# Splitting the evacuation of the transposed, normalised input between the Scalar and Vector engines, with new semaphores for the two halves

A Trainium2 kernel in raw Bass, reviewed for correctness before it was run.

## The reference

~~~python
import math
import jax, jax.numpy as jnp
from jax import lax
import numpy as np
D_MODEL = 1024
BATCH = 1
SEQ = 128
DEPTH = 1
DEC_BATCH = 1
DEC_SEQ = 1024
PAST_LEN = 128
GRID_W = 64
D_MIX = D_MODEL
D_POOL = D_MIX // 2
D_LRU = D_MIX - D_POOL
D_IN = D_POOL + 2 * D_LRU
POOL_WINDOWS = (2, 4, 8, 16)
N_POOL_GROUPS = len(POOL_WINDOWS)
POOL_GROUP_W = D_POOL // N_POOL_GROUPS
N_LRU_HEADS = 8
LRU_HEAD_DIM = D_LRU // N_LRU_HEADS
CONV_W = 4
CONV_LEFT = CONV_W // 2
LRU_C = 8.0
N_EXPERTS = 16
EC_FACTOR = 2
D_EXPERT = 1024
N_MOD = 6
EPS = 1e-6
kernel_name = "hybrid_pool_rglru_ec_diffusion_step"
def _rmsnorm(x, g):
    xf = x.astype(jnp.float32)
    y = xf * lax.rsqrt(jnp.mean(xf * xf, axis=-1, keepdims=True) + EPS)
    return (y * g.astype(jnp.float32)).astype(x.dtype)
def _window_mean(u, w, axis):
    u0 = jnp.moveaxis(u, axis, 0)
    L = u0.shape[0]
    uf = u0.astype(jnp.float32)
    cs = jnp.concatenate([jnp.zeros_like(uf[:1]), jnp.cumsum(uf, axis=0)], axis=0)
    t = jnp.arange(L)
    lo = jnp.clip(t - w // 2, 0, L)
    hi = jnp.clip(t + (w - w // 2), 0, L)
    cnt = (hi - lo).astype(jnp.float32).reshape((L,) + (1,) * (u0.ndim - 1))
    m = (cs[hi] - cs[lo]) / cnt
    return jnp.moveaxis(m.astype(u.dtype), 0, axis)
def _pool_mixer(u, rows, w_pool, pool_scale):
    B, L, _ = u.shape
    ug = u.reshape(B, L, N_POOL_GROUPS, POOL_GROUP_W)
    outs = []
    for g, w in enumerate(POOL_WINDOWS):
        x_g = ug[:, :, g, :]
        if rows is None:
            m = _window_mean(x_g, w, 1)
        else:
            grid = x_g.reshape(B, rows, GRID_W, POOL_GROUP_W)
            m = _window_mean(_window_mean(grid, w, 2), w, 1).reshape(B, L, POOL_GROUP_W)
        outs.append(m - x_g)
    d = jnp.stack(outs, axis=2)
    y = jnp.einsum('blgc,gcd->blgd', d, w_pool).reshape(B, L, D_POOL)
    return y * pool_scale
def _conv_centred(x, w_conv, b_conv):
    L = x.shape[1]
    xp = jnp.pad(x, ((0, 0), (CONV_LEFT, CONV_W - 1 - CONV_LEFT), (0, 0)))
    y = b_conv
    for k in range(CONV_W):
        y = y + w_conv[k] * xp[:, k:k + L, :]
    return y
def _lin_combine(e1, e2):
    a1, b1 = e1
    a2, b2 = e2
    return a1 * a2, a2 * b1 + b2
def _rglru(xc, w_a, b_a, w_x, b_x, lam, h0, reverse):
    B, L, C = xc.shape
    xh = xc.reshape(B, L, N_LRU_HEADS, LRU_HEAD_DIM)
    r = jax.nn.sigmoid(jnp.einsum('blhi,hij->blhj', xh, w_a) + b_a).reshape(B, L, C)
    i = jax.nn.sigmoid(jnp.einsum('blhi,hij->blhj', xh, w_x) + b_x).reshape(B, L, C)
    log_a = -LRU_C * r.astype(jnp.float32) * jax.nn.softplus(-lam.astype(jnp.float32))
    a = jnp.exp(log_a)
    mult = jnp.sqrt(jnp.maximum(-jnp.expm1(2.0 * log_a), 0.0))
    b = mult * (i * xc).astype(jnp.float32)
    A, Bc = lax.associative_scan(_lin_combine, (a, b), axis=1, reverse=reverse)
    return A * h0.astype(jnp.float32)[:, None, :] + Bc
def _ec_moe(h, w_router, w_exp_gate, w_exp_up, w_exp_down):
    B, L, D = h.shape
    N = B * L
    flat = h.reshape(N, D)
    aff = jax.nn.softmax(jnp.einsum('nd,de->ne', flat, w_router).astype(jnp.float32), axis=-1)
    cap = EC_FACTOR * N // N_EXPERTS
    g, idx = lax.top_k(aff.T, cap)
    xs = flat[idx]
    hid = jax.nn.silu(jnp.einsum('ecd,edf->ecf', xs, w_exp_gate)) * jnp.einsum('ecd,edf->ecf', xs, w_exp_up)
    out = jnp.einsum('ecf,efd->ecd', hid, w_exp_down) * g[..., None].astype(h.dtype)
    y = jnp.zeros((N, D), h.dtype).at[idx.reshape(-1)].add(out.reshape(-1, D))
    return y.reshape(B, L, D)
def _layer(x, mod, h0, rows, p, want_state):
    shift1, scale1, gate1, shift2, scale2, gate2 = jnp.split(mod, N_MOD, axis=-1)
    hn = _rmsnorm(x, p['g_norm_mix']) * (1 + scale1) + shift1
    proj = jnp.einsum('bld,dk->blk', hn, p['w_in'])
    u_pool = proj[..., :D_POOL]
    u_lru = proj[..., D_POOL:D_POOL + D_LRU]
    u_gate = proj[..., D_POOL + D_LRU:]
    y_pool = _pool_mixer(u_pool, rows, p['w_pool'], p['pool_scale'])
    xc = _conv_centred(u_lru, p['w_conv'], p['b_conv'])
    hf = _rglru(xc, p['w_gate_a'][0], p['b_gate_a'][0], p['w_gate_x'][0], p['b_gate_x'][0], p['lru_lambda'][0], h0[:, 0], False)
    hb = _rglru(xc, p['w_gate_a'][1], p['b_gate_a'][1], p['w_gate_x'][1], p['b_gate_x'][1], p['lru_lambda'][1], h0[:, 1], True)
    y_lru = jax.nn.gelu(u_gate) * (hf + hb).astype(x.dtype)
    mix = jnp.einsum('blk,kd->bld', jnp.concatenate([y_pool, y_lru], axis=-1), p['w_out'])
    x = x + gate1 * mix
    hn2 = _rmsnorm(x, p['g_norm_ffn']) * (1 + scale2) + shift2
    x = x + gate2 * _ec_moe(hn2, p['w_router'], p['w_exp_gate'], p['w_exp_up'], p['w_exp_down'])
    if want_state:
        st = jnp.stack([hf[:, -1], hb[:, 0]], axis=1).astype(x.dtype)
        return x, st
    return x, None
def setup_inputs(seed: int = 0) -> dict:
    key = jax.random.key(seed)
    ks = jax.random.split(key, 32)
    f32 = jnp.float32
    nrm = lambda k, shape, s: jax.random.normal(k, shape, f32) * s
    u = jax.random.uniform(ks[20], (DEPTH, 2, D_LRU), f32, 0.9, 0.999)
    sig = u ** (1.0 / LRU_C)
    lam = jnp.log(sig) - jnp.log1p(-sig)
    return {
        'x_prompt': nrm(ks[0], (BATCH, SEQ, D_MODEL), 1.0),
        'x_sample': nrm(ks[1], (DEC_BATCH, DEC_SEQ, D_MODEL), 1.0),
        'state_rglru': nrm(ks[2], (DEC_BATCH, DEPTH, 2, D_LRU), 0.5),
        'c': nrm(ks[3], (DEC_BATCH, D_MODEL), 1.0),
        'c_ctx': nrm(ks[4], (D_MODEL,), 1.0),
        'w_mod': nrm(ks[5], (DEPTH, D_MODEL, N_MOD * D_MODEL), 0.5 * D_MODEL ** -0.5),
        'b_mod': nrm(ks[6], (DEPTH, N_MOD * D_MODEL), 0.01),
        'g_norm_mix': 1.0 + nrm(ks[7], (DEPTH, D_MODEL), 0.02),
        'g_norm_ffn': 1.0 + nrm(ks[8], (DEPTH, D_MODEL), 0.02),
        'w_in': nrm(ks[9], (DEPTH, D_MODEL, D_IN), D_MODEL ** -0.5),
        'w_pool': nrm(ks[10], (DEPTH, N_POOL_GROUPS, POOL_GROUP_W, POOL_GROUP_W), POOL_GROUP_W ** -0.5),
        'pool_scale': 0.5 + nrm(ks[11], (DEPTH, D_POOL), 0.1),
        'w_conv': nrm(ks[12], (DEPTH, CONV_W, D_LRU), CONV_W ** -0.5),
        'b_conv': nrm(ks[13], (DEPTH, D_LRU), 0.01),
        'w_gate_a': nrm(ks[14], (DEPTH, 2, N_LRU_HEADS, LRU_HEAD_DIM, LRU_HEAD_DIM), LRU_HEAD_DIM ** -0.5),
        'b_gate_a': nrm(ks[15], (DEPTH, 2, N_LRU_HEADS, LRU_HEAD_DIM), 0.01),
        'w_gate_x': nrm(ks[16], (DEPTH, 2, N_LRU_HEADS, LRU_HEAD_DIM, LRU_HEAD_DIM), LRU_HEAD_DIM ** -0.5),
        'b_gate_x': nrm(ks[17], (DEPTH, 2, N_LRU_HEADS, LRU_HEAD_DIM), 0.01),
        'lru_lambda': lam,
        'w_out': nrm(ks[18], (DEPTH, D_MIX, D_MODEL), D_MIX ** -0.5),
        'w_router': nrm(ks[19], (DEPTH, D_MODEL, N_EXPERTS), D_MODEL ** -0.5),
        'w_exp_gate': nrm(ks[21], (DEPTH, N_EXPERTS, D_MODEL, D_EXPERT), D_MODEL ** -0.5),
        'w_exp_up': nrm(ks[22], (DEPTH, N_EXPERTS, D_MODEL, D_EXPERT), D_MODEL ** -0.5),
        'w_exp_down': nrm(ks[23], (DEPTH, N_EXPERTS, D_EXPERT, D_MODEL), D_EXPERT ** -0.5),
        'g_final': 1.0 + nrm(ks[24], (D_MODEL,), 0.02),
    }
def reference(x_prompt, x_sample, state_rglru, c, c_ctx, w_mod, b_mod, g_norm_mix, g_norm_ffn, w_in, w_pool, pool_scale, w_conv, b_conv, w_gate_a, b_gate_a, w_gate_x, b_gate_x, lru_lambda, w_out, w_router, w_exp_gate, w_exp_up, w_exp_down, g_final):
    B = x_prompt.shape[0]
    rows = x_sample.shape[1] // GRID_W
    h0_ctx = jnp.zeros((B, 2, D_LRU), x_prompt.dtype)
    xp = x_prompt
    xs = x_sample
    states = []
    for l in range(DEPTH):
        p = {
            'g_norm_mix': g_norm_mix[l], 'g_norm_ffn': g_norm_ffn[l], 'w_in': w_in[l],
            'w_pool': w_pool[l], 'pool_scale': pool_scale[l], 'w_conv': w_conv[l], 'b_conv': b_conv[l],
            'w_gate_a': w_gate_a[l], 'b_gate_a': b_gate_a[l], 'w_gate_x': w_gate_x[l], 'b_gate_x': b_gate_x[l],
            'lru_lambda': lru_lambda[l], 'w_out': w_out[l], 'w_router': w_router[l],
            'w_exp_gate': w_exp_gate[l], 'w_exp_up': w_exp_up[l], 'w_exp_down': w_exp_down[l],
        }
        mod_ctx = (jnp.einsum('d,dk->k', jax.nn.silu(c_ctx), w_mod[l]) + b_mod[l])[None, None, :]
        mod_lat = (jnp.einsum('bd,dk->bk', jax.nn.silu(c), w_mod[l]) + b_mod[l])[:, None, :]
        xp, st = _layer(xp, mod_ctx, h0_ctx, None, p, True)
        xs, _ = _layer(xs, mod_lat, state_rglru[:, l], rows, p, False)
        states.append(st)
    y_prompt = _rmsnorm(xp, g_final)
    y_sample = _rmsnorm(xs, g_final)
    new_state_rglru = jnp.stack(states, axis=1)
    return (y_prompt, y_sample, new_state_rglru)
_drawn_inputs = setup_inputs
def setup_inputs(seed=0):
    import zlib
    import numpy as np
    out = dict(_drawn_inputs(seed))
    spreads = {}
    factors = {'state_rglru': 2.879,
     'g_norm_mix': 5.114,
     'g_norm_ffn': 8.0,
     'pool_scale': 2.851,
     'b_gate_a': 8.0,
     'b_gate_x': 8.0,
     'g_final': 2.857}
    for name, (base, spread) in spreads.items():
        noise = np.random.default_rng([zlib.crc32(name.encode()), seed]).standard_normal(out[name].shape)
        drawn = base * np.exp(spread * noise) if base else spread * noise
        out[name] = __import__('jax').numpy.asarray(drawn.astype(out[name].dtype))
    for name, factor in factors.items():
        out[name] = (out[name] * factor).astype(out[name].dtype)
    return out
~~~

## The kernel before

This version passed the check below.

Parts that the change does not touch are left out, as marked.

~~~python
from contextlib import ExitStack
import numpy as np
import concourse.bass as bass
from concourse import mybir
D = 1024
P = 128
KC = D // P
N_LAT, N_CTX = 1024, 128
T = N_LAT + N_CTX
NT = T // P
CTX_TILE = NT - 1
SEG = T // 3
GRID_W, GRID_H = 64, N_LAT // 64
PAD = 8
PW = GRID_W + 2 * PAD
PH = GRID_H + 2 * PAD
NG = 4
LC = 4
CONV_W = 4
NE, CAP_L, CAP_C = 16, 128, 16
CAP = CAP_L + CAP_C
EPS = 1e-6
UW = 256
UN = KC * UW
RAW = 6
TILES_A = 4
SPLIT = 4
UPE = 12
ROWS = {}
# ... lines 30 to 37 left out
def hybrid_step_kernel(nc, x_prompt, x_sample, state_rglru, c, c_ctx, w_mod, b_mod, g_norm_mix, g_norm_ffn,
# ... lines 39 to 42 left out
    ACT = mybir.ActivationFunctionType
    ALU = mybir.AluOpType
    AX = mybir.AxisListType
# ... lines 46 to 53 left out
    JOB = {j: n for n, j in enumerate(j for j in order if j[0] != "M")}
    NJOBS = len(JOB)
    POOL_ORDER = (3, 2, 1, 0)
    IN_CHUNK = {"P": 0, "L": 4, "E": 8}
# ... lines 58 to 66 left out
    UNIT = {u: n for n, u in enumerate(units)}
# ... lines 68 to 73 left out
    h_rows = nc.dram_tensor("h_rows", [T, D], f32).ap()
    y_rows = nc.dram_tensor("y_rows", [T, D], f32).ap()
    ctx = ExitStack()
    phase1, phase2, moe = ExitStack(), ExitStack(), ExitStack()
    def sb(name, shape, dt=f32, stack=ctx):
        return stack.enter_context(nc.sbuf_tensor(name, shape, dt))
    def sem(name):
        return ctx.enter_context(nc.semaphore(name))
    with ctx:
        ps = ctx.enter_context(nc.psum_tensor("ps", [P, 8, 512], f32))
# ... lines 84 to 135 left out
        UL, UC = 2, N_LAT + 5
# ... lines 137 to 145 left out
        NI = GRID_W + GRID_H + N_CTX
# ... lines 147 to 159 left out
        aff_c = sb("aff_c", [NE, N_CTX], stack=phase2)
        aff_w = [sb(f"aff_w{i}", [NE, max(TILES_A * P, N_LAT - TILES_A * P)], stack=phase2) for i in range(2)]
        top_a, top_ai, top_af = sb("top_a", [NE, CAP_L], stack=phase2), sb("top_ai", [NE, CAP_L], u32, stack=phase2), sb("top_af", [NE, CAP_L], stack=phase2)
        top_b, top_bi = sb("top_b", [NE, CAP_L], stack=phase2), sb("top_bi", [NE, CAP_L], u32, stack=phase2)
# ... lines 164 to 171 left out
        x_c = sb("x_c", [CAP_C, D], stack=moe)
        xt = sb("xt", [P, KC, 2, CAP], f32r, stack=moe)
        gate_f = sb("gate_f", [P, 2, 2, CAP], stack=moe)
        gate_s = sb("gate_s", [P, 2, 2, CAP], stack=moe)
        up_f = sb("up_f", [P, 2, CAP], stack=moe)
        hid_f = sb("hid_f", [P, 2, 2, CAP], stack=moe)
        hid = sb("hid", [P, KC, 2, CAP], f32r, stack=moe)
        down, down_c = sb("down", [P, KC, CAP_L], stack=moe), sb("down_c", [P, KC, CAP_C], stack=moe)
        o_l = sb("o_l", [CAP_L, D], stack=moe)
        o_c = sb("o_c", [CAP_C, D], stack=moe)
        o_part = sb("o_part", [P, P], stack=moe)
        junk2 = sb("junk2", [P, D], stack=moe)
        g_fin = sb("g_fin", [P, D], stack=moe)
        moe.close()
        loaded = [sem(f"unit_loaded_{i}") for i in range(RAW)]
        rows_loaded, ident_loaded = sem("rows_loaded"), sem("ident_loaded")
        x_loaded = [sem(f"x_loaded_{t}") for t in range(NT)]
        small_loaded = sem("small_loaded")
        res_loaded = [sem(f"res_loaded_{i}") for i in range(2)]
        ones_ready = sem("ones_ready")
        vecs_turned, vecs_ready, silu_ready = sem("vecs_turned"), sem("vecs_ready"), sem("silu_ready")
        mods_done, mod1_ready, mod2_ready = sem("mods_done"), sem("mod1_ready"), sem("mod2_ready")
        mod_rows_ready, mod1_turned, part_ready = sem("mod_rows_ready"), sem("mod1_turned"), sem("part_ready")
        half_ready, sq_ready, rstd_ready, xn_ready = sem("half_ready"), sem("sq_ready"), sem("rstd_ready"), sem("xn_ready")
        job_done, job_read = sem("job_done"), sem("job_read")
        lam_act, lam_dve, rate_ready = sem("lam_act"), sem("lam_dve"), sem("rate_ready")
        pads_ready, up_ready, conv_done = sem("pads_ready"), sem("up_ready"), sem("conv_done")
        decay_ready, scan_done, gelu_used = sem("decay_ready"), sem("scan_done"), sem("gelu_used")
        box_ready, pooled = sem("box_ready"), sem("pooled")
        diag_ready, rows_spread, rows_kept = sem("diag_ready"), sem("rows_spread"), sem("rows_kept")
        state_turned, state_kept, state_stored = sem("state_turned"), sem("state_kept"), sem("state_stored")
        act_step, dve_step, pool_step = sem("act_step"), sem("dve_step"), sem("pool_step")
        w_out_hi, w_out_lo, y_out_hi, y_out_lo = (sem("w_out_hi"), sem("w_out_lo"), sem("y_out_hi"), sem("y_out_lo"))
        mix_done, mix_read, x1_ready = sem("mix_done"), sem("mix_read"), sem("x1_ready")
        sq2_ready, rstd2_ready, xn2_ready, hn2_ready = sem("sq2_ready"), sem("rstd2_ready"), sem("xn2_ready"), sem("hn2_ready")
        h_stored = [sem(f"h_stored_{i}") for i in range(2)]
        y_stored = [sem(f"y_stored_{i}") for i in range(2)]
        hn2_turned, hn2_t_ready, logits_done = sem("hn2_turned"), sem("hn2_t_ready"), sem("logits_done")
        max_ready, exp_ready, probs_ready = sem("max_ready"), sem("exp_ready"), sem("probs_ready")
        probs_turned, aff_ready = sem("probs_turned"), sem("aff_ready")
        top_ready, top_turned, routed = sem("top_ready"), sem("top_turned"), sem("routed")
        gi_ready, gathered, x_turned, xt_hi, xt_lo = (sem("gather_index_ready"), sem("gathered"), sem("x_turned"),
                                                      sem("xt_hi"), sem("xt_lo"))
        xt_c_hi, xt_c_lo = sem("xt_c_hi"), sem("xt_c_lo")
        hi_done, lo_done, unit_done = sem("hi_done"), sem("lo_done"), sem("unit_done")
        psum_read, silu_done, mul_done = sem("psum_read"), sem("silu_done"), sem("mul_done")
        hid_hi, hid_lo = sem("hid_hi"), sem("hid_lo")
        rows_turned, out_scaled, scattered = sem("rows_turned"), sem("out_scaled"), sem("scattered")
        rows_copied, parts_spread = sem("rows_copied"), sem("parts_spread")
# ... lines 221 to 228 left out
        SMALL = 16 * 12
        END_STEP = 8
        def tile(s):
            return slice(TILES[s] * P, (TILES[s] + 1) * P)
        LAG = 3
# ... lines 234 to 236 left out
        def stream(t):
            return 1 if t == CTX_TILE else 0
        def unit_source(kind, u):
            w = {"mod": w_mod, "in": w_in, "out": w_out}[kind]
            return w[0, :, u * UW:(u + 1) * UW].rearrange("(k p) n -> p k n", p=P)
# ... lines 242 to 248 left out
        TILES = list(range(NT - 1)) + [CTX_TILE]
# ... lines 250 to 254 left out
        EARLY_ROWS = ("c", "c_ctx", "g_mix", "g_ffn", "pool_scale")
        block = ctx.enter_context(nc.Block())
        @block.sync
        def _(sp):
            def wait_used(n):
# ... lines 260 to 264 left out
                else:
                    sp.wait_ge(job_done, 1 + max(JOB[(x, k)] for x, a in IN_CHUNK.items() for k in range(4)
                                                 if (a + k) // 2 == u))
            def load_unit(n):
                kind, u = units[n]
                if n >= RAW:
                    wait_used(n - RAW)
                sp.dma_start(raw[:, slot(n), :, :], unit_source(kind, u)).then_inc(loaded[slot(n)], 16)
            for name, (a, b) in ROWS.items():
                if name not in EARLY_ROWS:
# ... lines 275 to 277 left out
            def load_residual(s):
                if s >= 2:
                    sp.wait_ge(x1_ready, s - 1)
                else:
                    sp.wait_ge(scan_done, 2 * LC)
                    sp.wait_ge(job_read, NJOBS)
                    sp.wait_ge(gelu_used, LC)
                    sp.wait_ge(pooled, NG)
                sp.dma_start(x_res[:, s % 2, :], x_tile(TILES[s])).then_inc(res_loaded[s % 2], 16)
            EXPERTS = {"g": w_exp_gate, "u": w_exp_up, "d": w_exp_down}
            def load_expert(e, j):
                kind, k = ("gu"[j % 2], j // 2) if j < 8 else ("d", j - 8)
                first = not isinstance(e, int)
                w = EXPERTS[kind]
                src = w[0, bass.ds(e, 1), :, k * UW:(k + 1) * UW] if first else w[0, e:e + 1, :, k * UW:(k + 1) * UW]
                sp.dma_start(raw[:, slot(MOE0 + j), :, :], src.rearrange("o (k p) n -> p (o k) n", p=P))\
                  .then_inc(loaded[slot(MOE0 + j)], 16)
            for s in range(NT):
                load_residual(s)
            for j in range(UPE):
                if j < RAW:
                    sp.wait_ge(mix_done, NT)
                else:
                    sp.wait_ge(lo_done, j - RAW + 1)
                load_expert(0, j)
            with sp.Fori(1, NE) as e:
                for j in range(UPE):
                    sp.wait_ge(lo_done, e * UPE + (j - RAW + 1))
                    load_expert(e, j)
            sp.dma_start(g_fin[:, :], g_final.partition_broadcast(P)).then_inc(g_fin_loaded, 16)
            sp.wait_ge(scattered, 32 * (NE - 1))
            for t in range(NT + 4):
                if t < NT:
                    if t % 2 == 0:
                        sp.wait_ge(lo_done, (NE - 1) * UPE + (UPE - RAW) + t // 2 + 1)
                    sp.dma_start(y_end(t), y_rows[t * P:(t + 1) * P, :]).then_inc(y_loaded[t], 16)
                if t >= 4:
                    sp.wait_ge(end_ready, t - 3)
                    sp.dma_start(out_tile(t - 4), y_end(t - 4)).then_inc(stored, 16)
            sp.wait_ge(stored, 16 * NT)
            sp.wait_ge(last_stored, 32)
            sp.wait_ge(state_stored, 16)
        @block.scalar
        def _(act):
            steps = [0]
            def link(ins):
                ins.then_inc(act_step, 1)
                steps[0] += 1
                act.wait_ge(act_step, steps[0])
            act.dma_start(ident[:, :], identity).then_inc(ident_loaded, 16)
            for name in EARLY_ROWS:
                a, b = ROWS[name]
                act.dma_start(rows_in[a:b, :], sources[name].rearrange("(r n) -> r n", n=P)).then_inc(rows_loaded, 16)
            act.dma_start(rows_st[:, :], state_rglru[0, 0].rearrange("r (k n) -> (r k) n", n=P)).then_inc(rows_loaded, 16)
            for t in range(NT):
                act.dma_start(x_in[:, t, :], x_tile(t)).then_inc(x_loaded[t], 16)
            act.wait_ge(vecs_ready, 2)
            a = ROWS["c"][0]
            act.activation(silu_c[:, :, :], vecs[:, a:a + 16].rearrange("p (s k) -> p k s", s=2), ACT.Silu)\
               .then_inc(silu_ready, 1)
            for t in range(NT):
                act.wait_ge(x_loaded[t], 16)
                act.activation(junk0[:, :], x_in[:, t, :], ACT.Square, accum_out=sumsq[:, 0, t:t + 1]).then_inc(sq_ready, 1)
                act.wait_ge(sq_ready, t + 1)
            link(act.activation(lam_t[:, 0, :], vec("lam"), ACT.Abs))
            act.activation(lam_t[:, 1, :], lam_t[:, 0, :], ACT.Exp, scale=-1.0).then_inc(lam_act, 1)
            act.wait_ge(lam_dve, 1)
            act.activation(lam_t[:, 3, :], lam_t[:, 2, :], ACT.Ln).then_inc(lam_act, 1)
            def bank_parts(j, dst):
                for n in range(3):
                    yield ps[:, 3 * (j % 2) + n, 0:SEG], dst[:, n * SEG:(n + 1) * SEG]
            def out_weight_high(u):
                if u == 0:
                    act.wait_ge(scan_done, 2 * LC)
                    act.wait_ge(pooled, NG)
                act.wait_ge(loaded[slot(OUT0 + u)], loads(OUT0 + u))
                act.activation(w_hi[:, u, :, :], raw[:, slot(OUT0 + u), :, :], ACT.Copy).then_inc(w_out_hi, 1)
            for job in order:
                if job[0] == "M":
                    continue
                j = JOB[job]
                kind, k = job[0], job[1]
                if job == ("E", LC - 1):
                    out_weight_high(0)
                if kind == "x":
                    if k == 0:
                        act.wait_ge(mod1_ready, 1)
                    act.wait_ge(job_done, j + 1)
                    for n, (a, b, s) in enumerate(((0, 512, 0), (512, N_LAT, 0), (N_LAT, T, 1))):
                        last_i = act.activation(h_t[:, k, a:b], ps[:, 3 * (j % 2) + n, 0:b - a], ACT.Identity,
                                                scale=scale_a[:, k, s:s + 1], bias=mod[:, SHIFT1 + k, s:s + 1])
                    last_i.then_inc(job_read, 1)
                elif kind == "L":
                    if k == 0:
                        act.wait_ge(up_ready, 1)
                    else:
                        act.wait_ge(conv_done, k)
                    act.wait_ge(job_done, j + 1)
                    b = 3 * (j % 2)
                    act.activation(up[:, UL:UL + SEG], ps[:, b, 0:SEG], ACT.Copy)
                    act.activation(up[:, UL + SEG:UL + 2 * SEG], ps[:, b + 1, 0:SEG], ACT.Copy)
                    act.activation(up[:, UL + 2 * SEG:UL + N_LAT], ps[:, b + 2, 0:N_LAT - 2 * SEG], ACT.Copy)
                    act.activation(up[:, UC:UC + N_CTX], ps[:, b + 2, N_LAT - 2 * SEG:SEG], ACT.Copy).then_inc(job_read, 1)
                elif kind == "P":
                    q = POOL_ORDER.index(k)
                    act.wait_ge(pads_ready, 1)
                    if q >= 2:
                        act.wait_ge(pooled, q - 1)
                    act.wait_ge(job_done, j + 1)
                    for n in range(3):
                        rows = (SEG if n < 2 else N_LAT - 2 * SEG) // GRID_W
                        at = n * SEG // GRID_W
                        act.activation(pad_l[:, q % 2, at:at + rows, PAD:PAD + GRID_W],
                                       ps[:, 3 * (j % 2) + n, 0:rows * GRID_W].rearrange("p (r w) -> p r w", w=GRID_W),
                                       ACT.Copy)
                    act.activation(pad_c[:, q % 2, PAD:PAD + N_CTX], ps[:, 3 * (j % 2) + 2, N_LAT - 2 * SEG:SEG],
                                   ACT.Copy).then_inc(job_read, 1)
                elif kind == "E":
                    if k > 0:
                        act.wait_ge(gelu_used, k)
                    else:
                        act.wait_ge(conv_done, LC)
                    act.wait_ge(job_done, j + 1)
                    for src, dst in bank_parts(j, gelu):
                        last_i = act.activation(dst, src, ACT.Gelu_apprx_tanh)
                    last_i.then_inc(job_read, 1)
                elif kind == "G":
                    _, k, r, ax = job
                    d = 2 * k + r
                    m = r * LC + k
                    if ax == 0:
                        if d > 0:
                            act.wait_ge(scan_done, d)
                        act.wait_ge(job_done, j + 1)
                        for src, dst in bank_parts(j, r_a):
                            last_i = act.activation(dst, src, ACT.Sigmoid, bias=vec("b_gate_a")[:, m:m + 1])
                        last_i.then_inc(job_read, 1)
                    else:
                        act.wait_ge(job_done, j + 1)
                        for src, dst in bank_parts(j, i_b):
                            last_i = act.activation(dst, src, ACT.Sigmoid, bias=vec("b_gate_x")[:, m:m + 1])
                        last_i.then_inc(job_read, 1)
                        act.wait_ge(rate_ready, 1)
                        act.wait_ge(job_read, JOB[("G", k, r, 0)] + 1)
                        link(act.activation(tau[:, :], r_a[:, :], ACT.Tanh, scale=rate[:, 0, m:m + 1]))
                        act.activation(r_a[:, :], r_a[:, :], ACT.Exp, scale=rate[:, 1, m:m + 1])
                        act.activation(tau[:, :], tau[:, :], ACT.Sqrt).then_inc(decay_ready, 1)
                elif kind == "O":
                    act.wait_ge(job_done, j + 1)
                    for src, dst in bank_parts(j, y_t[:, k, :]):
                        last_i = act.activation(dst, src, ACT.Copy, scale=vec("pool_scale")[:, k:k + 1])
                    last_i.then_inc(job_read, 1)
            def mixer_high(s):
                if s >= 2:
                    act.wait_ge(mix_done, s - 1)
                act.activation(y_hi[:, s % 2, :, 0:P], y_t[:, :, tile(s)], ACT.Copy).then_inc(y_out_hi, 1)
            for q in range(16):
# ... lines 435 to 440 left out
                if q == 7:
                    act.wait_ge(gelu_used, LC)
                    act.wait_ge(job_read, NJOBS)
                    act.wait_ge(part_ready, NMOD2)
                    mixer_high(0)
            mixer_high(1)
            for s in range(NT + 1):
# ... lines 448 to 459 left out
                if s < NT:
# ... lines 461 to 468 left out
                    for h in range(2):
                        last_i = act.activation(hn2_t[:, s % 2, 4 * h:4 * h + 4, :],
                                                ps[:, 4 + h, :].rearrange("p (k n) -> p k n", k=4), ACT.Copy)
                    last_i.then_inc(hn2_t_ready, 1)
            def split_high(e, j):
                m = e * UPE + j
# ... lines 475 to 495 left out
            def input_high(e):
# ... lines 497 to 499 left out
                for h in range(2):
                    last_i = act.activation(xt[:, 4 * h:4 * h + 4, 0, 0:CAP_L],
                                            ps[:, 6 + h, :].rearrange("p (k n) -> p k n", k=4), ACT.Copy)
                last_i.then_inc(xt_hi, 1)
            def expert(e, is_first, is_last):
                for j in range(UPE):
# ... lines 506 to 536 left out
        def _(pool):
# ... lines 538 to 550 left out
            for t in range(NT):
                root(0, t, sq_ready, rstd_ready)
            pool.wait_ge(job_done, KC)
            pool.memset(w_gates[:, :, :, :, :], 0.0).then_inc(pool_step, 1)
            pool.memset(pad_l[:, :, :, :], 0.0).then_inc(pool_step, 1)
# ... lines 556 to 568 left out
            pool.dma_start(w_r[:, :, :], w_router[0].rearrange("(k p) e -> p k e", p=P)).then_inc(small_loaded, 16)
            pool.nop().then_inc(pads_ready, 1)
            def doubling(g, first, middle, final, take, size):
                spans, a, b = [], 0, size
# ... lines 573 to 590 left out
            for q, g in enumerate(POOL_ORDER):
                if q > 0:
                    pool.wait_ge(pooled, q)
                pool.wait_ge(job_read, JOB[("P", g)] + 1)
                doubling(g, pad_c[:, q % 2, :], box_c, along_line(box_c[g % 2], 0, N_CTX), along_line, N_CTX)
                doubling(g, pad_l[:, q % 2, :, :], wide, tall[:, PAD:PAD + GRID_H, :], along_row, GRID_W)
                doubling(g, tall, high, along_column(high[g % 2], 0, GRID_H), along_column, GRID_H)
                pool.nop().then_inc(box_ready, 1)
            pool.wait_ge(state_kept, 1)
            pool.dma_start(new_state[0, 0].rearrange("r (k n) -> (r k) n", n=P), st_rows[:, :])\
# ... lines 601 to 613 left out
            def pause(before):
                if not (isinstance(before, int) and before == 0):
                    pool.wait_ge(paused, before)
                pool.tensor_tensor(spare[:, 1:2], spare[:, 0:1], spare[:, 0:1], ALU.add).then_inc(paused, 1)
            def gather(e, paused_before):
                if not (isinstance(e, int) and e == 0):
# ... lines 620 to 626 left out
            def scatter(e, paused_before):
                pool.wait_ge(out_scaled, e + 1)
                pause(paused_before)
                pool.indirect_dma_start(y_rows, bass.IndirectOffsetOnAxis(ap=si_lat[:, :], axis=0), o_l[:, :], None,
                                        compute_op=ALU.add).then_inc(scattered, 16)
                pool.indirect_dma_start(y_rows.rearrange("t (k n) -> (t k) n", n=P),
                                        bass.IndirectOffsetOnAxis(ap=si_ctx[:, :], axis=0), o_part[:, :], None,
                                        compute_op=ALU.add).then_inc(scattered, 16)
                pool.wait_ge(scattered, e * 32 + 32)
            gather(0, 0)
# ... lines 637 to 661 left out
        def _(dve):
# ... lines 663 to 675 left out
            dve.wait_ge(lam_act, 1)
            dve.tensor_scalar(lam_t[:, 2, :], lam_t[:, 1, :], 1.0, None, ALU.add).then_inc(lam_dve, 1)
            dve.wait_ge(lam_dve, 1)
            link(dve.tensor_scalar(lam_t[:, 4, :], lam_t[:, 2, :], -1.0, None, ALU.add))
            link(dve.tensor_scalar(lam_t[:, 5, :], lam_t[:, 4, :], 0.0, None, ALU.is_equal))
            link(dve.tensor_tensor(lam_t[:, 4, :], lam_t[:, 4, :], lam_t[:, 5, :], ALU.add))
            link(dve.reciprocal(lam_t[:, 4, :], lam_t[:, 4, :]))
            dve.wait_ge(lam_act, 2)
            link(dve.tensor_tensor(lam_t[:, 3, :], lam_t[:, 3, :], lam_t[:, 5, :], ALU.add))
            link(dve.tensor_tensor(lam_t[:, 3, :], lam_t[:, 3, :], lam_t[:, 4, :], ALU.mult))
            link(dve.tensor_tensor(lam_t[:, 3, :], lam_t[:, 3, :], lam_t[:, 1, :], ALU.mult))
            link(dve.tensor_scalar(lam_t[:, 0, :], vec("lam"), -1.0, 0.0, ALU.mult, ALU.max))
            link(dve.tensor_tensor(lam_t[:, 0, :], lam_t[:, 0, :], lam_t[:, 3, :], ALU.add))
            link(dve.tensor_scalar(rate[:, 0, :], lam_t[:, 0, :], 4.0, None, ALU.mult))
            dve.tensor_scalar(rate[:, 1, :], lam_t[:, 0, :], -8.0, None, ALU.mult).then_inc(rate_ready, 1)
            def add_bias(a, b):
                v = vecs[:, a:b].unsqueeze(2).broadcast_to([P, b - a, 2])
                link(dve.tensor_tensor(mod[:, a:b, :], ps[:, 6, 2 * a:2 * b].rearrange("p (k s) -> p k s", s=2), v, ALU.add))
            def one_plus_scale(a, g):
                return dve.scalar_tensor_tensor(out=scale_a[:, :, :], in0=mod[:, a:a + KC, :], scalar=1.0,
                                                in1=vec(g).unsqueeze(2).broadcast_to([P, KC, 2]),
                                                op0=ALU.add, op1=ALU.mult)
            for u in range(0, NMOD1, 2):
                dve.wait_ge(mods_done, u + 2)
                dve.tensor_copy(mod_rows[:, u * UW:(u + 2) * UW], ps[0:2, u // 2, :]).then_inc(mod_rows_ready, 1)
            dve.wait_ge(mod1_turned, 1)
            add_bias(0, 2 * NMOD1)
            one_plus_scale(SCALE1, "g_mix").then_inc(mod1_ready, 1)
            SEQS = ((UL, 0, N_LAT), (UC, N_LAT, N_CTX))
            def conv(k):
                w0 = ROWS["w_conv"][0]
                dve.wait_ge(job_read, JOB[("L", k)] + 1)
                if k >= 2:
                    dve.wait_ge(job_done, JOB[("G", k - 2, 1, 1)] + 1)
                for o, a, n in SEQS:
                    u = up[:, o - 2:o - 2 + n]
                    link(dve.tensor_scalar(xc[:, k % 2, a:a + n], u, vecs[:, w0 + k:w0 + k + 1],
                                           vec("b_conv")[:, k:k + 1], ALU.mult, ALU.add))
                for tap in range(1, CONV_W):
                    for i, (o, a, n) in enumerate(SEQS):
                        u = up[:, o - 2 + tap:o - 2 + tap + n]
                        ins = dve.scalar_tensor_tensor(out=xc[:, k % 2, a:a + n], in0=u,
                                                       scalar=vecs[:, w0 + LC * tap + k:w0 + LC * tap + k + 1],
                                                       in1=xc[:, k % 2, a:a + n], op0=ALU.mult, op1=ALU.add)
                        if tap == CONV_W - 1 and i == 1:
                            ins.then_inc(conv_done, 1)
                        elif i == 1:
                            link(ins)
            def scan(k, r):
                d = 2 * k + r
                m = r * LC + k
                dve.wait_ge(decay_ready, d + 1)
                link(dve.tensor_tensor(i_b[:, :], i_b[:, :], xc[:, k % 2, :], ALU.mult))
                link(dve.scalar_tensor_tensor(out=tau[:, :], in0=r_a[:, :], scalar=1.0, in1=tau[:, :],
                                              op0=ALU.add, op1=ALU.mult))
                link(dve.tensor_tensor(i_b[:, :], i_b[:, :], tau[:, :], ALU.mult))
                dst = y_t[:, LC + k, :] if r == 0 else tau[:, :]
                for n, (a, b) in enumerate(((0, N_LAT), (N_LAT, T))):
                    def run(x):
                        x = x[:, a:b]
                        return x if r == 0 else x[:, ::-1]
                    start = states[:, m:m + 1] if n == 0 else 0.0
                    link(dve.tensor_tensor_scan(run(dst), run(r_a[:, :]), run(i_b[:, :]), start, ALU.mult, ALU.add))
                end = T - 1 if r == 0 else N_LAT
                link(dve.tensor_copy(st_out[:, m:m + 1], dst[:, end:end + 1]))
                if r == 1:
                    dve.tensor_tensor(y_t[:, LC + k, :], y_t[:, LC + k, :], tau[:, :], ALU.add).then_inc(scan_done, 1)
                    dve.wait_ge(scan_done, d + 1)
                else:
                    dve.nop().then_inc(scan_done, 1)
            def pooling(g):
                q = POOL_ORDER.index(g)
# ... lines 748 to 759 left out
            def gated(k):
                dve.wait_ge(job_read, JOB[("E", k)] + 1)
                dve.tensor_tensor(y_t[:, LC + k, :], y_t[:, LC + k, :], gelu[:, 0:T], ALU.mult).then_inc(gelu_used, 1)
            def modulate(u):
# ... lines 764 to 787 left out
            modulate(1)
            dve.wait_ge(job_done, KC)
            link(dve.memset(up[:, 0:UL], 0.0))
            link(dve.memset(up[:, UL + N_LAT:UC], 0.0))
# ... lines 792 to 835 left out
            link(one_plus_scale(SCALE2, "g_ffn"))
            dve.nop().then_inc(mod2_ready, 1)
            dve.wait_ge(pooled, NG)
            for q in range(16):
# ... lines 840 to 864 left out
            ROUNDS = CAP_L // 8
# ... lines 866 to 873 left out
            def softmax_max(t):
                dve.wait_ge(logits_done, t + 1)
                dve.tensor_reduce(logit_max[:, t:t + 1], ps[:, 6, 0:NE], AX.X, ALU.max, negate=True).then_inc(max_ready, 1)
            def softmax_rows(t):
                dve.wait_ge(exp_ready, t + 1)
# ... lines 879 to 888 left out
            for s in range(NT + 1):
                if s < NT:
# ... lines 891 to 899 left out
                    dve.wait_ge(mix_read, s + 1)
                    dve.tensor_tensor(x1[:, s % 2, :], x1[:, s % 2, :], x_res[:, s % 2, :], ALU.add).then_inc(x1_ready, 1)
                if s >= 1:
                    softmax_max(s - 1)
# ... lines 904 to 923 left out
            link(dve.tensor_copy(rev_bf[:, :], top_bi[:, ::-1]))
            dve.tensor_scalar(rev_bf[:, :], rev_bf[:, :], float(TILES_A * P), None, ALU.add).then_inc(top_ready, 1)
            link(dve.tensor_copy(top_cf[:, :], top_ci[:, :]))
            dve.tensor_scalar(top_cf[:, :], top_cf[:, :], float(N_LAT), None, ALU.add).then_inc(top_ready, 1)
            dve.wait_ge(top_turned, 6)
            link(dve.tensor_copy(pair[:, :, :], ps[:, 4, 0:4 * NE].rearrange("p (n e) -> p n e", n=4)))
            dve.tensor_tensor(g_lat[:, :], pair[:, 0, :], pair[:, 2, :], ALU.max).then_inc(routed, 1)
            dve.tensor_tensor(pair_d[:, 0, :], pair[:, 0, :], pair[:, 2, :], ALU.is_ge).then_inc(dve_step, 1)
            dve.tensor_tensor(pair_d[:, 1, :], pair[:, 1, :], pair[:, 3, :], ALU.subtract).then_inc(dve_step, 1)
# ... lines 933 to 944 left out
            dve.tensor_copy(g2_cols[:, :].rearrange("p (k n) -> p k n", n=CAP_C),
                            mod[:, GATE2:GATE2 + KC, 1].unsqueeze(2).broadcast_to([P, KC, CAP_C])).then_inc(rows_copied, 1)
            dve.wait_ge(routed, 5)
            def column(x, e):
# ... lines 949 to 1067 left out
            dve.wait_ge(out_scaled, NE)
            dve.tensor_tensor(x_l[:, :], x_l[:, :], o_l[:, :], ALU.add).then_inc(sum_ready, 1)
            dve.tensor_tensor(x_c[:, :], x_c[:, :], o_c[:, :], ALU.add).then_inc(sum_ready, 1)
            dve.wait_ge(sum_ready, 2)
            dve.wait_ge(rstd4_ready, 1)
# ... lines 1073 to 1078 left out
        def _(pe):
# ... lines 1080 to 1084 left out
            for u in range(NMOD1):
                n = UNIT[("mod", u)]
                pe.wait_ge(loaded[slot(n)], loads(n))
                for k in range(KC):
                    ins = pe.matmul(ps[0:2, u // 2, (u % 2) * UW:(u % 2 + 1) * UW], silu_c[:, k, :], raw[:, slot(n), k, :],
                                    start=(k == 0), stop=(k == KC - 1))
                ins.then_inc(mods_done, 1)
            for ch in range(2 * NMOD1):
                pe.wait_ge(mod_rows_ready, ch // 4 + 1)
                ins = pe.transpose(ps[:, 6, 2 * ch:2 * ch + 2], mod_rows[:, ch * P:(ch + 1) * P], ident[0:2, 0:2])
            ins.then_inc(mod1_turned, 1)
            def modulate(u):
                pe.wait_ge(part_ready, u + 1)
                for i in range(2):
                    for s in range(2):
                        col = 2 * (2 * (NMOD1 + u) + i) + s
                        ins = pe.matmul(ps[:, 6, col:col + 1], part[:, u % 2, s, i * P:(i + 1) * P], ones[:, 0:1],
                                        start=True, stop=True)
                ins.then_inc(mods_done, 1)
            for job in order:
                if job[0] == "M":
                    if job[1] == 1:
                        pe.wait_ge(mod1_ready, 1)
                        pe.wait_ge(ones_ready, 1)
                    if job[1] > 0:
                        modulate(job[1] - 1)
                    continue
                j = JOB[job]
                b = 3 * (j % 2)
                if j >= 2:
                    pe.wait_ge(job_read, j - 1)
                kind, k = job[0], job[1]
                if kind == "x":
                    if k == 0:
                        pe.wait_ge(xn_ready, NT)
                    for t in range(NT):
                        ins = pe.transpose(ps[:, b + t // 4, (t % 4) * P:(t % 4 + 1) * P], x_in[:, t, k * P:(k + 1) * P],
                                           ident[:, :])
                    ins.then_inc(job_done, 1)
                elif kind in IN_CHUNK:
                    ch = IN_CHUNK[kind] + k
                    n = UNIT[("in", ch // 2)]
                    if job == ("L", 0):
                        pe.wait_ge(job_read, KC)
                    pe.wait_ge(loaded[slot(n)], loads(n))
                    for kk in range(KC):
                        for seg in range(3):
                            ins = pe.matmul(ps[:, b + seg, 0:SEG], raw[:, slot(n), kk, (ch % 2) * P:(ch % 2 + 1) * P],
                                            h_t[:, kk, seg * SEG:(seg + 1) * SEG], start=(kk == 0), stop=(kk == KC - 1))
                    ins.then_inc(job_done, 1)
                elif kind == "G":
                    _, k, r, ax = job
                    pe.wait_ge(small_loaded, SMALL)
                    pe.wait_ge(conv_done, k + 1)
                    for seg in range(3):
                        ins = pe.matmul(ps[:, b + seg, 0:SEG], w_gates[:, ax, r, k, :],
                                        xc[:, k % 2, seg * SEG:(seg + 1) * SEG], start=True, stop=True)
                    ins.then_inc(job_done, 1)
                else:
                    pe.wait_ge(pooled, POOL_ORDER.index(k) + 1)
                    for seg in range(3):
                        ins = pe.matmul(ps[:, b + seg, 0:SEG], w_p[:, k, :], y_t[:, k, seg * SEG:(seg + 1) * SEG],
                                        start=True, stop=True)
                    ins.then_inc(job_done, 1)
            modulate(NMOD2 - 1)
            pe.wait_ge(scan_done, 2 * LC)
# ... lines 1151 to 1154 left out
            for q in range(16):
# ... lines 1156 to 1158 left out
                pe.matmul(ps[:, 6 + q % 2, :], ones[:, :], box[q % 2][:, PH * GRID_W - 512:], start=True, stop=True)\
                  .then_inc(rows_spread, 1)
            pe.wait_ge(job_read, NJOBS)
            pe.wait_ge(gelu_used, LC)
            pe.wait_ge(rows_kept, 16)
# ... lines 1164 to 1283 left out
_INS = ["x_prompt", "x_sample", "state_rglru", "c", "c_ctx", "w_mod", "b_mod", "g_norm_mix", "g_norm_ffn", "w_in",
        "w_pool", "pool_scale", "w_conv", "b_conv", "w_gate_a", "b_gate_a", "w_gate_x", "b_gate_x", "lru_lambda",
        "w_out", "w_router", "w_exp_gate", "w_exp_up", "w_exp_down", "g_final"]
_OUTS = [((1, N_CTX, D), "float32"), ((1, N_LAT, D), "float32"), ((1, 1, 2, LC * P), "float32")]
# ... lines 1288 to 1297 left out
def kernel(**inputs):
# ... lines 1299 to 1305 left out
    for name in _INS + list(consts):
        a = np.ascontiguousarray(inputs[name] if name in inputs else consts[name])
        arrays[f"in_{name}_dram"] = a
        args.append(nc.dram_tensor(f"in_{name}_dram", a.shape, _mybir.dt.from_np(a.dtype), kind="ExternalInput").ap())
    for i, (shape, dtype) in enumerate(_OUTS):
        args.append(nc.dram_tensor(f"out_{i}_dram", shape, _mybir.dt.from_np(np.dtype(dtype)),
# ... lines 1312 to 1316 left out
~~~

## The change

The eight "x" jobs transpose the normalised input into PSUM, and ScalarE alone used to apply scale and shift while copying each result into `h_t`. The change gives odd chunks to VectorE as a two-scalar `tensor_scalar` and leaves even chunks on ScalarE, so the two bank triples drain in parallel. TensorE paces itself on `x_even_read` and `x_odd_read`. ScalarE then joins the halves and raises `job_read` by `KC` at once, so every later count keeps its meaning.

~~~diff
--- before.py
+++ after.py
@@ -192,8 +192,9 @@
         vecs_turned, vecs_ready, silu_ready = sem("vecs_turned"), sem("vecs_ready"), sem("silu_ready")
         mods_done, mod1_ready, mod2_ready = sem("mods_done"), sem("mod1_ready"), sem("mod2_ready")
         mod_rows_ready, mod1_turned, part_ready = sem("mod_rows_ready"), sem("mod1_turned"), sem("part_ready")
         half_ready, sq_ready, rstd_ready, xn_ready = sem("half_ready"), sem("sq_ready"), sem("rstd_ready"), sem("xn_ready")
+        x_even_read, x_odd_read = sem("x_even_read"), sem("x_odd_read")
         job_done, job_read = sem("job_done"), sem("job_read")
         lam_act, lam_dve, rate_ready = sem("lam_act"), sem("lam_dve"), sem("rate_ready")
         pads_ready, up_ready, conv_done = sem("pads_ready"), sem("up_ready"), sem("conv_done")
         decay_ready, scan_done, gelu_used = sem("decay_ready"), sem("scan_done"), sem("gelu_used")
@@ -316,8 +317,9 @@
                     sp.dma_start(out_tile(t - 4), y_end(t - 4)).then_inc(stored, 16)
             sp.wait_ge(stored, 16 * NT)
             sp.wait_ge(last_stored, 32)
             sp.wait_ge(state_stored, 16)
+        X_PARTS = ((0, 512, 0), (512, N_LAT, 0), (N_LAT, T, 1))
         @block.scalar
         def _(act):
             steps = [0]
             def link(ins):
@@ -358,16 +360,21 @@
                 j = JOB[job]
                 kind, k = job[0], job[1]
                 if job == ("E", LC - 1):
                     out_weight_high(0)
-                if kind == "x":
+                if kind == "x" and k % 2:
+                    if k == KC - 1:
+                        act.wait_ge(x_even_read, KC // 2)
+                        act.wait_ge(x_odd_read, KC // 2)
+                        act.nop().then_inc(job_read, KC)
+                elif kind == "x":
                     if k == 0:
                         act.wait_ge(mod1_ready, 1)
                     act.wait_ge(job_done, j + 1)
-                    for n, (a, b, s) in enumerate(((0, 512, 0), (512, N_LAT, 0), (N_LAT, T, 1))):
+                    for n, (a, b, s) in enumerate(X_PARTS):
                         last_i = act.activation(h_t[:, k, a:b], ps[:, 3 * (j % 2) + n, 0:b - a], ACT.Identity,
                                                 scale=scale_a[:, k, s:s + 1], bias=mod[:, SHIFT1 + k, s:s + 1])
-                    last_i.then_inc(job_read, 1)
+                    last_i.then_inc(x_even_read, 1)
                 elif kind == "L":
                     if k == 0:
                         act.wait_ge(up_ready, 1)
                     else:
@@ -700,8 +707,16 @@
                 dve.tensor_copy(mod_rows[:, u * UW:(u + 2) * UW], ps[0:2, u // 2, :]).then_inc(mod_rows_ready, 1)
             dve.wait_ge(mod1_turned, 1)
             add_bias(0, 2 * NMOD1)
             one_plus_scale(SCALE1, "g_mix").then_inc(mod1_ready, 1)
+            dve.wait_ge(mod1_ready, 1)
+            for k in range(1, KC, 2):
+                j = JOB[("x", k)]
+                dve.wait_ge(job_done, j + 1)
+                for n, (a, b, s) in enumerate(X_PARTS):
+                    ins = dve.tensor_scalar(h_t[:, k, a:b], ps[:, 3 * (j % 2) + n, 0:b - a], scale_a[:, k, s:s + 1],
+                                            mod[:, SHIFT1 + k, s:s + 1], ALU.mult, ALU.add)
+                ins.then_inc(x_odd_read, 1)
             SEQS = ((UL, 0, N_LAT), (UC, N_LAT, N_CTX))
             def conv(k):
                 w0 = ROWS["w_conv"][0]
                 dve.wait_ge(job_read, JOB[("L", k)] + 1)
@@ -1110,10 +1125,12 @@
                         modulate(job[1] - 1)
                     continue
                 j = JOB[job]
                 b = 3 * (j % 2)
-                if j >= 2:
-                    pe.wait_ge(job_read, j - 1)
+                if job[0] == "x" and j >= 2:
+                    pe.wait_ge(x_odd_read if j % 2 else x_even_read, j // 2)
+                elif j >= 2:
+                    pe.wait_ge(job_read, max(j - 1, KC))
                 kind, k = job[0], job[1]
                 if kind == "x":
                     if k == 0:
                         pe.wait_ge(xn_ready, NT)
~~~

## The check

The check is the build for the chip, then a run in the instruction-level simulator with its race detector on. The run must end, and the outputs must be finite and agree with the reference within bounds. The ways it can end:

A. it passes
B. a data race: two accesses to the same memory (SBUF, PSUM or DRAM) that nothing orders, a PSUM bank conflict among them
C. a semaphore race: a wait that different increments can meet, or an increment or clear that is not ordered with a wait and can change what the wait sees
D. deadlock or hang: instructions wait on each other for ever, whether the build finds the cycle, the simulator stops, or the run times out
E. NaN or inf turns up in an output or on the way
F. wrong values: finite, but they differ from the reference by more than the check allows
G. a read of memory that was never written or still holds another tile's data, or an access out of bounds
H. the build refuses the kernel: no space, an operand or instruction that the hardware rules do not allow, or a check of the builder such as low-precision accumulation
I. the chip stops the program with an error

## The review, before the run

**PSUM reuse in the x jobs.** Job j uses banks `3*(j%2)` to `3*(j%2)+2`. Even jobs therefore use banks 0-2, drained by ScalarE, and odd jobs use banks 3-5, drained by VectorE. The two readers never share a bank.
- TensorE waits `x_odd_read if j % 2 else x_even_read, j // 2`. For j=2 that is even>=1 (job 0 drained), for j=3 odd>=1 (job 1), for j=6 even>=3 (job 4), and for j=7 odd>=3 (job 5). Each wait names the previous tenant of the same banks.
- This needs j == k for x jobs. The existing `job_done, KC` waits and `("L", 0)` gate already assume that these jobs come first.

**Handover to later jobs.** ScalarE waits `x_even_read, KC // 2` and `x_odd_read, KC // 2`, which are 4 and 4, matching four increments each. It then issues `act.nop().then_inc(job_read, KC)`.
- A nop does not prove that earlier engine work is complete. Here the explicit waits do, including one on ScalarE's own increments.
- `job_read` therefore goes 0 to 8, and L0 makes it 9, as before. Only ScalarE is seen to increment it, so no wait has competing producers.
- The gate `max(j - 1, KC)` gives 8, 8, 9 for j=8, 9, 10. Jobs 8 and 9 overwrite banks only after all x reads.
- L0 reads all of `h_t` after `job_read, KC`, so VectorE's odd rows reach TensorE through ScalarE's join.
- The other visible `job_read` waits want at least 9. None wanted a value from 1 to 7 except the TensorE line that was replaced.

**VectorE operands.** `add_bias` is linked, and `dve.wait_ge(mod1_ready, 1)` follows `one_plus_scale`, so `mod` and `scale_a` have landed before they become pointer scalars. Each odd job waits `job_done, j + 1`. Only the third instruction increments `x_odd_read`. In-order completion on VectorE covers the first two, as `conv` already assumes for its last tap.

**Shapes and numerics.** `X_PARTS` covers 512, 512 and 128 columns, matching nine transposes in banks b, b+1 and b+2. There is one PSUM tensor input and two [P,1] scalars, a form `conv` already uses from SBUF. Scale then shift is the same formula, and at most the intermediate rounding differs. A top-k flip from that is very unlikely.

**Python and build.** `X_PARTS` is defined before both blocks that use it. Two more semaphores should leave the total below the 256 on the core, of which some are reserved. An increment of 8 on a nop is unusual beside the ones seen here. The Trainium skill's main page speaks of compute semaphores counting by 1, so a small build risk remains.

**Deadlock, the place that deserves the least trust.** VectorE now blocks in the odd loop until `job_done` reaches 8, before `modulate(0)` and `modulate(1)`. Two unseen facts matter.
- TensorE's first x job waits `xn_ready, NT`. No visible ScalarE or Pool code makes it, so VectorE probably does. If that loop followed the new code, x0 would never start. The omitted lines at the head of the VectorE block can hold it, and normalising early fits ScalarE's squares, which precede the `lam` work.
- TensorE's `("M", 1)` needs `part_ready`. If `order` placed it before the last x job, VectorE would wait for TensorE and TensorE for VectorE. Old VectorE code ran `modulate(1)` just before `job_done, KC`, which suggests overlap with x jobs and the M entries after them. The explicit `mod1_ready` wait at M1 leaves some doubt.

With those two orders as expected, the cycle x(j) to drain to x(j+2) always progresses. ScalarE's even work never waits directly on `x_odd_read` until the join.

Chances: A 0.72, B 0.04, C 0.03, D 0.12, E 0.01, F 0.03, G 0.01, H 0.03, I 0.01.

Forecast: A

## The result

The version passed the check.

## An earlier try

An earlier version of this change failed with a semaphore race:

~~~text
SemaphoreRace: Activation (I-334) increments semaphore 136:job_read from 1 to 2 and is not ordered after PE (I-3135)'s wait for it >= 1, which can be met by Activation (I-332) (incremented it to 1) and also by this update: on hardware the wait may pass after either.
~~~

From that version to this one:

~~~diff
--- before.py
+++ after.py
@@ -187,19 +187,19 @@
         rows_loaded, ident_loaded = sem("rows_loaded"), sem("ident_loaded")
         x_loaded = [sem(f"x_loaded_{t}") for t in range(NT)]
         small_loaded = sem("small_loaded")
         res_loaded = [sem(f"res_loaded_{i}") for i in range(2)]
         ones_ready = sem("ones_ready")
         vecs_turned, vecs_ready, silu_ready = sem("vecs_turned"), sem("vecs_ready"), sem("silu_ready")
         mods_done, mod1_ready, mod2_ready = sem("mods_done"), sem("mod1_ready"), sem("mod2_ready")
         mod_rows_ready, mod1_turned, part_ready = sem("mod_rows_ready"), sem("mod1_turned"), sem("part_ready")
         half_ready, sq_ready, rstd_ready, xn_ready = sem("half_ready"), sem("sq_ready"), sem("rstd_ready"), sem("xn_ready")
-        x_odd_read = sem("x_odd_read")
+        x_even_read, x_odd_read = sem("x_even_read"), sem("x_odd_read")
         job_done, job_read = sem("job_done"), sem("job_read")
         lam_act, lam_dve, rate_ready = sem("lam_act"), sem("lam_dve"), sem("rate_ready")
         pads_ready, up_ready, conv_done = sem("pads_ready"), sem("up_ready"), sem("conv_done")
         decay_ready, scan_done, gelu_used = sem("decay_ready"), sem("scan_done"), sem("gelu_used")
         box_ready, pooled = sem("box_ready"), sem("pooled")
         diag_ready, rows_spread, rows_kept = sem("diag_ready"), sem("rows_spread"), sem("rows_kept")
         state_turned, state_kept, state_stored = sem("state_turned"), sem("state_kept"), sem("state_stored")
         act_step, dve_step, pool_step = sem("act_step"), sem("dve_step"), sem("pool_step")
         w_out_hi, w_out_lo, y_out_hi, y_out_lo = (sem("w_out_hi"), sem("w_out_lo"), sem("y_out_hi"), sem("y_out_lo"))
@@ -356,28 +356,30 @@
                 act.activation(w_hi[:, u, :, :], raw[:, slot(OUT0 + u), :, :], ACT.Copy).then_inc(w_out_hi, 1)
             for job in order:
                 if job[0] == "M":
                     continue
                 j = JOB[job]
                 kind, k = job[0], job[1]
                 if job == ("E", LC - 1):
                     out_weight_high(0)
                 if kind == "x" and k % 2:
-                    act.wait_ge(x_odd_read, k // 2 + 1)
-                    act.nop().then_inc(job_read, 1)
+                    if k == KC - 1:
+                        act.wait_ge(x_even_read, KC // 2)
+                        act.wait_ge(x_odd_read, KC // 2)
+                        act.nop().then_inc(job_read, KC)
                 elif kind == "x":
                     if k == 0:
                         act.wait_ge(mod1_ready, 1)
                     act.wait_ge(job_done, j + 1)
                     for n, (a, b, s) in enumerate(X_PARTS):
                         last_i = act.activation(h_t[:, k, a:b], ps[:, 3 * (j % 2) + n, 0:b - a], ACT.Identity,
                                                 scale=scale_a[:, k, s:s + 1], bias=mod[:, SHIFT1 + k, s:s + 1])
-                    last_i.then_inc(job_read, 1)
+                    last_i.then_inc(x_even_read, 1)
                 elif kind == "L":
                     if k == 0:
                         act.wait_ge(up_ready, 1)
                     else:
                         act.wait_ge(conv_done, k)
                     act.wait_ge(job_done, j + 1)
                     b = 3 * (j % 2)
                     act.activation(up[:, UL:UL + SEG], ps[:, b, 0:SEG], ACT.Copy)
                     act.activation(up[:, UL + SEG:UL + 2 * SEG], ps[:, b + 1, 0:SEG], ACT.Copy)
@@ -1118,20 +1120,22 @@
                 if job[0] == "M":
                     if job[1] == 1:
                         pe.wait_ge(mod1_ready, 1)
                         pe.wait_ge(ones_ready, 1)
                     if job[1] > 0:
                         modulate(job[1] - 1)
                     continue
                 j = JOB[job]
                 b = 3 * (j % 2)
-                if j >= 2:
-                    pe.wait_ge(job_read, j - 1)
+                if job[0] == "x" and j >= 2:
+                    pe.wait_ge(x_odd_read if j % 2 else x_even_read, j // 2)
+                elif j >= 2:
+                    pe.wait_ge(job_read, max(j - 1, KC))
                 kind, k = job[0], job[1]
                 if kind == "x":
                     if k == 0:
                         pe.wait_ge(xn_ready, NT)
                     for t in range(NT):
                         ins = pe.transpose(ps[:, b + t // 4, (t % 4) * P:(t % 4 + 1) * P], x_in[:, t, k * P:(k + 1) * P],
                                            ident[:, :])
                     ins.then_inc(job_done, 1)
                 elif kind in IN_CHUNK:
~~~

## Which parts matter

Each of these was run through the same check:

- the change without its part at lines 362 to 362 (from `if kind == "x":`) of the kernel before: failed with a data race ("PsumBankConflict: PSUM bank conflict (core 0): Activation READ(ps) and the earlier DVE READ(ps) both use PSUM bank 3, partitions 0-31, and nothing orders them: the earlier instruction is DVE instruction #31 and engine Activation is only synchronized with DVE instructions through #30. Two engines may not access one 2048-byte PSUM bank within the same 32-partition quadrant at the same time, reads included and whether or not their bytes overlap (here partitions 0-127 on DVE and 0-127 on Activation): the bank is one single-ported RAM per partition and the ha")
- the change without its part at lines 704 to 704 (from `SEQS = ((UL, 0, N_LAT), (UC, N_LAT, N_CTX))`) of the kernel before: deadlocked ("DeadlockException: Deadlock detected! / simulate(): machine quiescent with 61 timeline(s) still parked — deadlock: /   core 0 I-1028: parked on SemWait { wait: SyncWait { sync_type: semaphore, id: 136, ant_name: Some("job_done"), wait_mode: sem_ge_imm, wait_value: Some(8), wait_reg: None }, receive_overhead_ns: 35 }")
- the change without its part at lines 1114 to 1115 (from `if j >= 2:`) of the kernel before: deadlocked ("DeadlockException: Deadlock detected! / simulate(): machine quiescent with 65 timeline(s) still parked — deadlock: /   core 0 I-1028: parked on SemWait { wait: SyncWait { sync_type: semaphore, id: 136, ant_name: Some("job_done"), wait_mode: sem_ge_imm, wait_value: Some(8), wait_reg: None }, receive_overhead_ns: 35 }")

## Why

The change holds because each reuse of an x job's banks, and the join's step of `job_read`, now waits for completed reads. The earlier try and three partial versions show where it would break.

**The join on ScalarE.** In the earlier try, odd trips ran `act.wait_ge(x_odd_read, k // 2 + 1)` and then `act.nop().then_inc(job_read, 1)`, while even trips raised `job_read` from the last activation. Counting increments, 0 to 1 is the last activation of k=0 and 1 to 2 is the nop of k=1. TensorE's wait for >= 1 is the gate of job 2. The detector reported that both updates could meet that wait.

The version before made the same steps with activations only and passed, so two increments from one engine were not enough to cause the report. The nop is what differs. The Trainium skill's page "PSUM — Partial Sum Buffer" says that a nop runs on the sequencer and does not wait for earlier engine work to finish. The nop waited for VectorE's job 1 and not for ScalarE's job 0. On hardware it could supply the first count while banks 0-2 were still being read, and job 2 would overwrite them. That last step is reasoning and was not run.

Now the only nop on `job_read` in the x section follows `act.wait_ge(x_even_read, KC // 2)` and `act.wait_ge(x_odd_read, KC // 2)`. Both reach 4, one of them through ScalarE's own completed activations. No earlier increment of `job_read` in the x section remains for it to overtake. L0's activations are issued after it, so 8 comes before 9. Dropping only the `x_even_read` wait was not run.

**Pacing of TensorE.** `pe.wait_ge(x_odd_read if j % 2 else x_even_read, j // 2)` names the previous tenant of the same three banks. With this part left out, the run deadlocked. In TensorE's order, job 2 first waits for `job_read` >= 1. In ScalarE's order, that count comes from the join after k=6, and k=2 before it waits for `job_done` >= 3. That count comes from job 2, so neither proceeds.

In `max(j - 1, KC)` only j=8 changes, from 7 to 8. Since `job_read` jumps from 0 to 8, either number passes at the same moment.

**VectorE's loop.** Without it, the run deadlocked as well. TensorE waits before job 3 for `x_odd_read` >= 1, and no instruction raises it. `job_done` stops at 3, so the reported wait for 8 never passes. The passing run also shows that the loop's place causes no cycle with `xn_ready` or the M entries of `order`.

**One reader for each bank triple.** Without the branch `if kind == "x" and k % 2:`, ScalarE also drains odd jobs. The detector then reported ScalarE and VectorE both reading bank 3, the first bank of the odd triple. Two engines' reads of one bank and quadrant conflict when nothing orders them. Splitting by the parity of k equals splitting by banks here because x jobs have j equal to k.

**Scalars of the new instruction.** `dve.wait_ge(mod1_ready, 1)` makes VectorE wait for its own write of `scale_a` before reading it as a pointer scalar. Leaving it out was not run.

The runs do not measure how much closer or further the results are from the reference. On that point the passing run shows that the outputs stay within bounds.

## On a chip

A simulator pass does not settle whether VectorE's multiply-then-add rounds on the chip as in the simulator; ScalarE's scale and bias are measured there as one rounding, by the Trainium skill's page "ScalarE: Activation LUTs", and a close router score could in principle fall the other way. Concurrent reads by the two engines rest on firmer ground, since the PSUM page reports accesses to different banks as clean on hardware. Nothing shown reports a run of this version on a chip.

## The review in hindsight

The forecast was right. The deciding step was "A nop does not prove that earlier engine work is complete. Here the explicit waits do, including one on ScalarE's own increments." The earlier try lacked exactly that wait on ScalarE's side, and it failed with a semaphore race. Working out tenants of the bank triples with numbers, for four of the jobs, was also sound, and the partial versions agree with it.

One step is too weak: "Only ScalarE is seen to increment it, so no wait has competing producers." In the earlier try both updates named by the detector came from Activation, and they still raced. A single engine does not settle it while one of its increments can overtake another. Here the order follows from no earlier increment of `job_read` being left in the x section for the join to overtake, and from the later activations being issued after it.

The largest reserve, on deadlock, concerned orders in parts left out above, and the passing run closed it.

## What to carry to other kernels

When work is split between two engines and one of them raises the old semaphore for both, check that a nop carrying the increment waits for its own engine's completions as well as the other's. Increments from one engine are not automatically ordered when some sit on engine instructions and some on nops. If a join replaces single counts with one jump, check every wait on the intermediate counts: one that gates work the join depends on has to move to the new semaphores, or the producer and the join wait for each other. Check that no two engines read the same PSUM bank and quadrant without an order, since reads conflict too.
